# A change to a kernel

A Trainium2 kernel in raw Bass. Each change is traced through the code before it is run; then its result is given, and at the end why.

## The inputs

From the reference program:

~~~python
D_MODEL = 1024
BATCH = 1
SEQ = 256
DEPTH = 1
DEC_BATCH = 1
DEC_SEQ = 512
PAST_LEN = 128
EPS = 1e-6
NEG_INF = -1e30
N_Q_HEADS = 16
N_KV_HEADS = 4
Q_PER_KV = N_Q_HEADS // N_KV_HEADS
HEAD_DIM = 64
ATTN_WIDTH = N_Q_HEADS * HEAD_DIM
KV_WIDTH = N_KV_HEADS * HEAD_DIM
WINDOW = 128
ATTN_BLOCK = 128
ROPE_THETA = 10000.0
D_INNER = 2 * D_MODEL
SSM_HEAD_DIM = 64
N_SSM_HEADS = D_INNER // SSM_HEAD_DIM
N_SSM_GROUPS = 4
HEADS_PER_GROUP = N_SSM_HEADS // N_SSM_GROUPS
D_STATE = 128
BC_WIDTH = N_SSM_GROUPS * D_STATE
CONV_DIM = D_INNER + 2 * BC_WIDTH
CONV_W = 7
CHUNK = 128
N_EXPERT_GROUPS = 4
EXPERTS_PER_GROUP = 8
N_EXPERTS = N_EXPERT_GROUPS * EXPERTS_PER_GROUP
TOP_K = 2
D_EXPERT = 512
ROW_BLOCK = 128
PROJ_SIZES = (ATTN_WIDTH, KV_WIDTH, KV_WIDTH, D_INNER, CONV_DIM, N_SSM_HEADS, N_SSM_HEADS, D_MODEL, D_MODEL)
D_PROJ = sum(PROJ_SIZES)
kernel_name = 'hybrid_swa_ssd_hmoe_encoder'
~~~

The reference program's inputs, by name, type and shape:

~~~text
x_prompt: float32 [1, 256, 1024]
x_sample: float32 [1, 512, 1024]
norm_mix: float32 [1, 1024]
w_in: float32 [1, 1024, 8768]
q_norm: float32 [1, 64]
k_norm: float32 [1, 64]
attn_sink: float32 [1, 16]
conv_w: float32 [1, 7, 3072]
conv_b: float32 [1, 3072]
a_log_fwd: float32 [1, 32]
a_log_bwd: float32 [1, 32]
dt_bias_fwd: float32 [1, 32]
dt_bias_bwd: float32 [1, 32]
d_skip: float32 [1, 32]
ssm_norm: float32 [1, 2048]
w_out_attn: float32 [1, 1024, 1024]
w_out_ssm: float32 [1, 2048, 1024]
w_o: float32 [1, 1024, 1024]
norm_ffn: float32 [1, 1024]
w_router_group: float32 [1, 1024, 4]
b_router_group: float32 [1, 4]
w_router_expert: float32 [1, 1024, 32]
b_router_expert: float32 [1, 32]
w_gate: float32 [1, 32, 1024, 512]
w_up: float32 [1, 32, 1024, 512]
w_down: float32 [1, 32, 512, 1024]
~~~

## The kernel

This version passes the check below. Parts that the changes do not touch are left out, as marked.

~~~python
from contextlib import ExitStack, nullcontext
import concourse.bass as bass
import numpy as np
from concourse import mybir
F32 = mybir.dt.float32
I32 = mybir.dt.int32
F32R = mybir.dt.float32r
ALU = mybir.AluOpType
ACT = mybir.ActivationFunctionType
AX = mybir.AxisListType
P = 128
SEQS = (256, 512)
TOK = sum(SEQS)
NT = TOK // P
FIRST = (0, SEQS[0] // P)
TILES = tuple(n // P for n in SEQS)
D = 1024
KD = D // P
EPS = 1e-6
HQ, HKV, HD = 16, 4, 64
# ... lines 21 to 40 left out
NG, NE_G, NEXP = 4, 8, 32
DE = 512
KE = DE // P
CAP = 96
# ... lines 45 to 48 left out
BIG = 1e30
# ... lines 50 to 65 left out
C_R4 = 5 * P
C_R8 = C_R4 + NG
C_EC = C_R8 + NE_G
C_BLK = C_EC + NEXP
NBI = 16
C_NH = C_BLK + NBI
C_SLOT = C_NH + 1
C_TOK = C_SLOT + CAP
# ... lines 74 to 83 left out
R_DTB, R_ALOG, R_SKIP, R_SINK = 0, 64, 128, 160
R_BR = 176
R_FFN = R_BR + NG + NEXP
R_N = R_FFN + D
# ... lines 88 to 114 left out
def open_stage(core):
    nc, own = core.nc, ExitStack()
    def sb(name, shape, dt=F32):
        return own.enter_context(nc.sbuf_tensor(name, shape, dt))
    def sem(name):
        return own.enter_context(nc.semaphore(name))
    return own, sb, sem
def passing_semaphores(core):
    core.passing = []
    def sem(name):
        core.passing.append(core.nc.alloc_semaphore(name))
        return core.passing[-1]
# ... lines 127 to 137 left out
    last, n = None, len(lhs)
# ... lines 139 to 154 left out
    return act.activation(out, out, ACT.Exp, scale=-0.5)
# ... lines 156 to 163 left out
def norm_and_transpose(core):
    nc = core.nc
    own, sb, _ = open_stage(core)
    sem = passing_semaphores(core)
    LOADS = ((0, 1), (1, 1), (2, 2), (4, 2))
    AHEAD = 3
    with own:
# ... lines 171 to 173 left out
        rstd = sb("norm_rstd", [P, NT])
# ... lines 175 to 261 left out
def step_sizes(core):
    nc = core.nc
    own, sb, _ = open_stage(core)
    core.passed = core.passing
    sem = passing_semaphores(core)
    H2 = 2 * SH
    with own:
# ... lines 269 to 279 left out
        low_ok, sums_done, exp_in_ok, exp_ok, sumT_ok, sumT_out = (
# ... lines 281 to 284 left out
        with nc.Block() as block:
# ... lines 286 to 294 left out
            def _(pe):
                pe.wait_ge(w_low_ok, 1)
                weights = [(w_pair.high[:, k, :], w_pair.low[:, k, :]) for k in range(KD)]
# ... lines 298 to 347 left out
            def _(dve):
# ... lines 349 to 353 left out
                bias = core.row[:, R_DTB:R_DTB + H2].unsqueeze(1).to_broadcast([P, NT, H2])
# ... lines 355 to 442 left out
def ssd_groups(core):
    nc = core.nc
    own, sb, _ = open_stage(core)
    core.passed = core.passing
    sem = passing_semaphores(core)
# ... lines 448 to 459 left out
    with own:
# ... lines 461 to 478 left out
        tr_mm, tr_left, cb_mm, cb_ok = sem("ssd_tr_mm"), sem("ssd_tr_left"), sem("ssd_cb_mm"), sem("ssd_cb_ok")
        xend_ok, st_mm, st_ok, sum_ok = sem("ssd_xend_ok"), sem("ssd_st_mm"), sem("ssd_st_ok"), sem("ssd_sum_ok")
        sums_in = [sem(f"ssd_sums_in{u}") for u in range(NDEC)]
        diff_ok, capped, exp_ok, decay_ok, y_mm, y_ok = (
# ... lines 483 to 506 left out
        with nc.Block() as block:
# ... lines 508 to 689 left out
            def _(pool):
# ... lines 691 to 704 left out
                def directions(g, t):
                    pool.wait_ge(decay_ok, NT * g + t + 1)
                    both = decays[t % NDEC]
# ... lines 708 to 837 left out
def attention(core):
    nc = core.nc
    own, sb, _ = open_stage(core)
    core.passed = core.passing
    sem = passing_semaphores(core)
    NQT, NKT, NV = HQ * HD // P, HKV * HD // P, HKV * HD // P
# ... lines 844 to 848 left out
    MW = 5
# ... lines 850 to 854 left out
    for t, _ in GROUPS:
# ... lines 856 to 867 left out
    with own:
# ... lines 869 to 873 left out
        VX, SQ, SPREAD, K_COS = HKV * TOK, (HKV + NV) * TOK, (HKV + NV) * TOK + 4 * PT, (HKV + NV) * TOK + 6 * PT
# ... lines 875 to 877 left out
        spread = [part.rearrange("p (t n c) -> p t n c", t=2, n=HKV) for part in (buffers[:, SPREAD:K_COS], *square)]
# ... lines 879 to 881 left out
        mean, rstd, part = (sb(f"att_{n}", [P, NT, HKV, MW]) for n in ("mean", "rstd", "part"))
# ... lines 883 to 887 left out
        late_in, gain_in, v_in = sem("att_late_in"), sem("att_gain_in"), sem("att_v_in")
# ... lines 889 to 908 left out
        with nc.Block() as block:
            @block.sync
            def _(sp):
                def rows(at, n):
# ... lines 913 to 916 left out
                def swapped_queries(u):
                    tiles = slice(u * NQT // 2, (u + 1) * NQT // 2)
# ... lines 919 to 923 left out
                for u in range(2):
                    tiles = slice(u * NQT // 2, (u + 1) * NQT // 2)
# ... lines 926 to 937 left out
            def _(pe):
# ... lines 939 to 997 left out
                def values(g):
# ... lines 999 to 1060 left out
            def _(act):
# ... lines 1062 to 1098 left out
                def normed(g):
                    t, kv = GROUPS[g]
                    act.wait_ge(den_ok, g + 1)
                    for c in range(QPK):
                        h = QPK * kv + c
                        p = score[g % NSLOT][:, c, 1:1 + window(t)[1] * P]
                        last = act.activation(p, p, ACT.Copy, scale=den[:, t, h:h + 1])
                    last.then_inc(act_norm_ok, 1)
# ... lines 1107 to 1178 left out
            def _(dve):
# ... lines 1180 to 1230 left out
                def normed(g):
                    t, kv = GROUPS[g]
                    h = QPK * kv
                    dve.wait_ge(p_ok, QPK * g + QPK)
                    if g < ACT_NORMS:
                        dve.reciprocal(den[:, t, h:h + QPK], den[:, t, h:h + QPK]).then_inc(den_ok, 1)
                        return
                    dve.reciprocal(den[:, t, h:h + QPK], den[:, t, h:h + QPK])
                    dve.drain()
                    for c in range(QPK):
                        p = score[g % NSLOT][:, c, 1:1 + window(t)[1] * P]
                        last = dve.tensor_scalar(p, p, den[:, t, h + c:h + c + 1], None, ALU.mult)
                    last.then_inc(norm_ok, 1)
# ... lines 1244 to 1282 left out
def outputs(core):
    nc = core.nc
    own, sb, sem = open_stage(core)
    core.passed = core.passing
# ... lines 1287 to 1289 left out
    TILES_AT = {m: (m,) for m in range(CUT)} | {CUT + m: (CUT + 2 * m, CUT + 2 * m + 1) for m in range(CUT // 2)}
    MEAN_AT = max(TILES_AT) + 1
    with own:
        yb = [sb(f"ssm_yb{u}", [P, NT, P]) for u in range(2)]
        zs = [sb(f"ssm_zs{u}", [P, TOK]) for u in range(NZS)]
        square, total, rstd = sb("ssm_square", [P, TOK]), sb("ssm_total", [P, TOK]), sb("ssm_rstd", [P, TOK])
# ... lines 1296 to 1301 left out
        core.wo = core.right("mix_wo", [P, KD, D], core.mixer)
# ... lines 1303 to 1308 left out
        tr_mm, silu_ok, gated, high_ok, sq_ok, summed, y_ok = (
# ... lines 1310 to 1317 left out
        with nullcontext(core.block) as block:
# ... lines 1319 to 1376 left out
            def _(pe):
                def transposes(ct):
# ... lines 1379 to 1385 left out
                    last.then_inc(tr_mm, 1)
                def project(m):
# ... lines 1388 to 1392 left out
                    tiles = TILES_AT.get(m, ())
# ... lines 1394 to 1422 left out
            def _(act):
# ... lines 1424 to 1441 left out
                for m in range(3 * OUT):
# ... lines 1443 to 1448 left out
                    if m == MEAN_AT:
                        act.wait_ge(mean_ok, 1)
                        first_root(act, rstd[:, :], square[:, :]).then_inc(rstd_ok, 1)
# ... lines 1452 to 1456 left out
            def _(pool):
# ... lines 1458 to 1460 left out
                for m in range(3 * OUT):
                    for ct in TILES_AT.get(m, ()):
                        pool.wait_ge(sq_ok, ct + 1)
                        pool.tensor_tensor(total[:, :], total[:, :], square[:, :], ALU.add).then_inc(summed, 1)
# ... lines 1465 to 1467 left out
            def _(dve):
                def gating(ct):
                    dve.wait_ge(tr_mm, ct + 1)
# ... lines 1471 to 1476 left out
                def low(ct):
                    pair, k = y_pair(ct)
                    dve.wait_ge(high_ok, ct + 1)
                    dve.scalar_tensor_tensor(pair.low[:, k, :], zs[ct % NZS][:, :],
                                             core.feat[:, P_GSSM + ct:P_GSSM + ct + 1],
                                             pair.high[:, k, :].bitcast(F32), ALU.mult, ALU.subtract).then_inc(y_ok, 1)
                def evict(m):
# ... lines 1484 to 1499 left out
                    else:
# ... lines 1501 to 1510 left out
                        dve.tensor_tensor(merged[:, c, :], merged[:, c, :], g[:, :], ALU.add).then_inc(gates_used, 1)
                for k in range(KD):
                    dve.wait_ge(attn_high_ok, k + 1)
                    dve.tensor_tensor(attn.low[:, k, :], merged[:, k, :], attn.high[:, k, :].bitcast(F32),
                                      ALU.subtract).then_inc(attn_ok, 1)
                for m in range(3 * OUT):
# ... lines 1517 to 1527 left out
                    if m == MEAN_AT:
                        dve.wait_ge(mean_mm, 1)
                        for s in range(2):
                            last = dve.tensor_scalar(square[:, by_sequence(s)], core.bank[4 + s][:, 0:SEQS[s]], EPS,
                                                     None, ALU.add)
# ... lines 1533 to 1535 left out
def mix_and_route(core):
    nc = core.nc
    own, sb, sem = open_stage(core)
    NL = NG + NEXP
# ... lines 1540 to 1546 stand in the diff
        h2T = [sb(f"mix_h2T{u}", [P, KD, P]) for u in range(2)]
        logit = sb("r_logit", [P, NT, NL])
        g_exp, g_pick, cand4 = sb("r_g_exp", [P, NT, NG]), sb("r_g_pick", [P, NT, NG]), sb("r_cand4", [P, NT, NG])
        g_top, g_best, g_w = sb("r_g_top", [P, NT]), sb("r_g_best", [P, NT]), sb("r_g_w", [P, NT])
        spread = sb("r_spread", [P, NT, NG, NE_G])
        e_logit, cand8 = sb("r_e_logit", [P, NT, NE_G]), sb("r_cand8", [P, NT, NE_G])
        e_top, e_best = sb("r_e_top", [P, 2, NT]), sb("r_e_best", [P, NT])
        e_pick = sb("r_e_pick", [P, 2, NT, NE_G])
        ratio = sb("r_ratio", [P, NT])
        takes = core.takes
        both, before = sb("r_both", [P, NT, NEXP]), sb("r_before", [P, NT + 1, NEXP])
        ranks = sb("r_ranks", [P, 2, NT * NEXP])
        w_o_flat = wo[:, :, :].rearrange("p k n -> p (k n)")
        at_slot = w_o_flat[:, 0:2 * NT * CAP].rearrange("p (j s) -> p j s", s=CAP)
        of_expert = w_o_flat[:, 2 * NT * CAP:2 * NT * CAP + 4 * NT * NEXP].rearrange("p (j s) -> p j s", s=2 * NEXP)
        none = sb("r_none", [CAP, NEXP])
        w_high = [part for n in range(2) for part in (core.pair[n].high, core.pair[n].low)]
        w_low, m_pair = core.wo_low, core.m_pair
        x_in = [sem(f"mix_x_in{t}") for t in range(NT)]
        h2_out = [sem(f"mix_h2_out{u}") for u in range(2)]
# ... lines 1567 to 1573 stand in the diff
        exp_in_ok, exp_ok, both_ok, rank_mm, table_ok, table_mm, slots_ok = (
            sem(f"r_{n}") for n in ("exp_in_ok", "exp_ok", "both_ok", "rank_mm", "table_ok", "table_mm", "slots_ok"))
        with nullcontext(core.block) as block:
            @block.sync
            def _(sp):
                sp.wait_ge(core.gates_used, D // P)
                for t in range(NT):
# ... lines 1581 to 1586 stand in the diff
                for t in range(NT):
                    if t == NT - 2:
                        sp.wait_ge(m_low_ok, NT)
                        for c in range(3, CHUNKS):
# ... lines 1591 to 1595 left out
                    sp.wait_ge(h2_ok, t + 1)
                    sp.dma_start(core.h2_rows[t * P:(t + 1) * P, :], h2[t % 2][:, :]).then_inc(h2_out[t % 2], 16)
# ... lines 1598 to 1604 left out
            def _(pe):
                def mix(t):
                    if t >= 2:
                        pe.wait_ge(x1_ok, t - 1)
                    pe.wait_ge(m_low_ok, t + 1)
                    for k in range(KD):
# ... lines 1611 to 1613 left out
                        for j in range(2):
                            out = core.bank[(2 * t + j) % 4][:, :]
                            columns = slice(k % 2 * D + j * 512, k % 2 * D + (j + 1) * 512)
                            pe.matmul(out, high, w_high[k // 2][:, columns], start=(k == 0), stop=False)
                            pe.matmul(out, high, w_low[:, k, j * 512:(j + 1) * 512], start=False, stop=False)
# ... lines 1619 to 1625 stand in the diff
                            pe.wait_ge(tr_free, n - 1)
# ... lines 1627 to 1658 stand in the diff
                    if t >= 2:
                        act.wait_ge(mm, t - 1)
                    act.activation(m_pair[t % 2].high[:, :, :], core.mergedT[:, :, t * P:(t + 1) * P], ACT.Copy).then_inc(m_high_ok, 1)
                act.wait_ge(core.gates_used, D // P)
                merged_high(0)
                for k in range(KD):
                    if k % 2 == 0:
                        act.wait_ge(core.wo_in[k // 2], 16)
                    act.activation(w_high[k // 2][:, k % 2 * D:(k % 2 + 1) * D], wo[:, k, :], ACT.Copy)\
                        .then_inc(w_high_ok, 1)
                merged_high(1)
                for t in range(NT):
                    act.wait_ge(x1_ok, t + 1)
                    if t >= 2:
                        act.wait_ge(h2_out[t % 2], 16 * (t // 2))
                    act.activation(h2[t % 2][:, :], x[:, t, :], ACT.Square, scale=D ** -0.5,
# ... lines 1675 to 1678 left out
                    for j in range(2):
                        n = 2 * t + j
                        act.wait_ge(tr_mm, n + 1)
                        if t >= 2 and j == 0:
                            act.wait_ge(r_mm, t - 1)
                        act.activation(h2T[t % 2][:, 4 * j:4 * j + 4, :],
                                       core.bank[4 + n % 2][:, :].rearrange("p (k t) -> p k t", k=4),
# ... lines 1686 to 1694 stand in the diff
                for u in range(2):
                    pool.memset(core.e_x[u][:, :], 0.0)
                def merged_low(t):
                    pool.wait_ge(m_high_ok, t + 1)
                    pool.tensor_tensor(m_pair[t % 2].low[:, :, :], core.mergedT[:, :, t * P:(t + 1) * P],
                                       m_pair[t % 2].high[:, :, :].bitcast(F32), ALU.subtract).then_inc(m_low_ok, 1)
                for t in range(2):
                    merged_low(t)
                for t in range(NT):
                    pool.wait_ge(mean_ok, t + 1)
                    rsqrt(core, pool, rstd[:, t:t + 1], mean[:, t:t + 1]).then_inc(rstd_ok, 1)
# ... lines 1706 to 1714 left out
            def _(dve):
                for k in range(KD):
                    dve.wait_ge(w_high_ok, k + 1)
# ... lines 1718 to 1802 stand in the diff
                                         ALU.add, ALU.add).then_inc(slots_ok, 1)
                then(dve.tensor_copy(core.slot_weight[:, :], core.bank[5][0:CAP, NEXP:2 * NEXP]))
                then(dve.tensor_scalar(none[:, :], token, SEQS[0] + 1.0, NO_ROW, ALU.is_lt, ALU.mult))
                dve.scalar_tensor_tensor(core.slot_late[:, :], token, -1.0 - SEQS[0], none[:, :], ALU.add, ALU.add)
# ... lines 1807 to 1812 left out
def lower_early(dve, core, c):
    dve.wait_ge(core.e_high_ok, c + 1)
    dve.tensor_tensor(core.pair[c].low[:, :], core.raw[c], core.pair[c].high[:, :].bitcast(F32),
                      ALU.subtract).then_inc(core.e_low_ok, 1)
# ... lines 1817 to 1827 left out
def load_chunk(sp, core, e, u, c):
    into = CHUNKS * u + c
    name, k = (("w_gate", KD), ("w_up", KD), ("w_down", KE))[c // 2]
    rows = core.expert_rows(name, e, k)[:, (c % 2) * (k // 2):(c % 2 + 1) * (k // 2), :]
    sp.dma_start(core.raw[into].rearrange("p (k n) -> p k n", k=k // 2), rows).then_inc(core.raw_in[into], 16)
def experts(core):
    nc = core.nc
    own, sb, sem = open_stage(core)
# ... lines 1836 to 1839 left out
    def down(e, c, last=False):
# ... lines 1841 to 1843 left out
    with own:
# ... lines 1845 to 1851 left out
        blocks, owner = sb("e_blocks", [P, NBI, NEXP]), sb("e_owner", [P, NBI + 1])
# ... lines 1853 to 1864 left out
        def lower_chunk(dve, n, at, u, c):
            dve.wait_ge(high_ok, at + 1)
            dve.tensor_tensor(pair[n].low[:, :], core.raw[CHUNKS * u + c], pair[n].high[:, :].bitcast(F32),
                              ALU.subtract).then_inc(low_ok, 1)
        def multiply(pe, n, at, lhs, k0, ks, outs, first, last):
            pe.wait_ge(low_ok, at + 1)
            width = len(outs) * 512
# ... lines 1872 to 1904 left out
        def pe_down(pe, e, u, n, last=False):
# ... lines 1906 to 1917 left out
        def act_out(act, e, u, i, last=False):
# ... lines 1919 to 1946 left out
        def dve_rows(dve, e, u):
            for j in range(2):
                dve.wait_ge(xh_ok, 2 * e + j + 1)
                k = slice(4 * j, 4 * j + 4)
                dve.tensor_tensor(xT[u].low[:, k, :],
                                  core.bank[TURN + j][:, 0:4 * CAP].rearrange("p (k r) -> p k r", k=4),
                                  xT[u].high[:, k, :].bitcast(F32), ALU.subtract).then_inc(xl_ok, 1)
        def dve_expert(dve, e, u, first=False, last=False):
# ... lines 1955 to 1971 left out
            dve.tensor_tensor(hT[u].low[:, :, :], core.bank[ACT_T][:, 0:KE * CAP].rearrange("p (k r) -> p k r", k=KE),
                              hT[u].high[:, :, :].bitcast(F32), ALU.subtract).then_inc(hl_ok, 1)
# ... lines 1974 to 1976 left out
        def sp_expert(sp, e, u, first=False):
# ... lines 1978 to 1982 left out
        def pool_expert(pool, e):
# ... lines 1984 to 1989 left out
            for rows, out, n in ((core.slot_row, core.out[0], SEQS[0]), (core.slot_late, core.out[1], SEQS[1])):
                pool.indirect_dma_start(
                    out=out[0, :, :], out_offset=bass.IndirectOffsetOnAxis(ap=rows[:, e:e + 1], axis=0),
                    in_=y[e % 2][:, :], in_offset=None,
                    bounds_check=n - 1, oob_is_err=False, compute_op=ALU.add).then_inc(y_out[e % 2], 16)
        def overflows(dve):
            def then(*_):
                dve.drain()
            then(dve.tensor_scalar(over[:, :], core.counts[:, :], float(CAP), None, ALU.is_gt))
            for n in range(2, NBLK):
                then(dve.scalar_tensor_tensor(over[:, :], core.counts[:, :], float(n * CAP), over[:, :],
                                              ALU.is_gt, ALU.add))
            then(dve.tensor_copy(until[0][:, :], over[:, :]))
            n, step = 0, 1
            while step < NEXP:
                a, b = until[n % 2], until[(n + 1) % 2]
                then(dve.tensor_copy(b[:, 0:step], a[:, 0:step]),
                     dve.tensor_tensor(b[:, step:NEXP], a[:, step:NEXP], a[:, 0:NEXP - step], ALU.add))
                n, step = n + 1, 2 * step
            until_all = until[n % 2]
            then(dve.tensor_tensor(core.shift[:, :], until_all[:, :], over[:, :], ALU.subtract))
            then(dve.tensor_scalar(core.shift[:, :], core.shift[:, :], float(CAP), float(-CAP), ALU.mult, ALU.add))
            wide = [P, NBI, NEXP]
            then(dve.tensor_tensor(blocks[:, :, :], until_all[:, :].unsqueeze(1).to_broadcast(wide),
                                   core.const[:, C_BLK:C_BLK + NBI].unsqueeze(2).to_broadcast(wide), ALU.is_le))
            then(dve.tensor_reduce(owner[:, 0:NBI], blocks[:, :, :], AX.X, ALU.add))
            then(dve.tensor_scalar(owner[:, 0:NBI], owner[:, 0:NBI], float(NEXP - 1), None, ALU.min),
                 dve.tensor_copy(owner[:, NBI:NBI + 1], until_all[:, NEXP - 1:NEXP]))
            dve.tensor_copy(core.overflow[:, :], owner[0:1, :])
        LAST = NEXP // 2 - 1
        END = [slot(0, c) for c in range(2)]
        with nullcontext(core.block) as block:
            @block.sync
            def _(sp):
                for c in range(EARLY, 4):
# ... lines 2025 to 2066 left out
            @block.vector
            def _(dve):
                dve_rows(dve, 0, 0)
                for c in range(EARLY, 4):
# ... lines 2071 to 2082 stand in the diff
    with own:
        wg, wu = sb("o_wg", [P, KD, DE]), sb("o_wu", [P, KD, DE])
        wd = sb("o_wd", [P, KE, D])
        h2, total = sb("o_h2", [P, NT, D]), sb("o_total", [P, NT, D])
# ... lines 2087 to 2093 left out
        y = sb("o_y", [CAP, D])
        rows_in, loaded, take_ok, x_mm, xt_ok, give_tr, give_ok, gate_up_mm, silu_ok, act_ok, down_mm, y_ok = (
            sem(f"o_{n}") for n in ("rows_in", "loaded", "take_ok", "x_mm", "xt_ok", "give_tr", "give_ok",
                                    "gate_up_mm", "silu_ok", "act_ok", "down_mm", "y_ok"))
        out_mm, out_ok, all_ok, stored = (sem(f"o_{n}") for n in ("out_mm", "out_ok", "all_ok", "stored"))
        OUTS = 2 * NT
        def each_block(eng, body, opening=None, closing=None):
            there = eng.value_load(core.overflow[0:1, NBI:NBI + 1], min_val=0, max_val=NOV)
            with eng.If(there > 0):
                if opening:
                    opening()
                with eng.Fori(0, NOV) as b:
                    with eng.If(there > b):
# ... lines 2107 to 2109 left out
        with nullcontext(core.block) as block:
            @block.sync
            def _(sp):
                def opening():
                    sp.dma_start(h2[:, :, :], core.h2_rows[0:TOK, :].rearrange("(t p) d -> p t d", p=P)).then_inc(rows_in, 16)
                    for t in range(NT):
                        sp.dma_start(total[:, t, :], core.out_tile(t)).then_inc(rows_in, 16)
                def body(b):
                    e = sp.value_load(core.overflow[0:1, bass.ds(b, 1)], min_val=0, max_val=NEXP - 1)
# ... lines 2119 to 2169 left out
            def _(dve):
                def opening():
                    wide = [P, 2 * NT, NEXP]
# ... lines 2173 to 2185 left out
                def body(b):
                    wide = [P, 2 * NT, CAP]
# ... lines 2188 to 2211 left out
                    for n in range(OUTS):
# ... lines 2213 to 2215 left out
                        dve.tensor_tensor(half, half, core.bank[n % 2][:, :], ALU.add).then_inc(out_ok, 1)
# ... lines 2217 to 2231 left out
def build(nc, d, out_prompt, out_sample, stages=None):
    core = Core()
    core.nc, core.d = nc, d
    core.out = (out_prompt, out_sample)
# ... lines 2236 to 2240 left out
    core.x_tile = lambda t: tile_rows((d["x_prompt"], d["x_sample"]), t)
    core.out_tile = lambda t: tile_rows(core.out, t)
    core.w_in = w_in
    core.w_in_cols = lambda col, width: w_in[:, :, bass.ds(col, width)]
    w_out_ssm = d["w_out_ssm"].rearrange("o (f k p) n -> (o p) f k n", p=P, f=2)
    w_out_attn = d["w_out_attn"].rearrange("o (k p) n -> (o p) k n", p=P)
    def piece_source(n):
# ... lines 2248 to 2250 left out
        columns = slice(c * P, (c + 1) * P)
        return w_out_ssm[:, f - 1, :, columns] if f else w_out_attn[:, :, columns]
    core.piece_source = piece_source
    core.y_ssd = nc.dram_tensor("y_ssd", (TOK, DI), F32, kind="Internal").ap()
    core.h2_rows = nc.dram_tensor("h2_rows", (TOK, D), F32, kind="Internal").ap()
    core.projected = nc.dram_tensor("projected", (SIDE_TILES * P, TOK), F32, kind="Internal").ap()
    core.halves = nc.dram_tensor("halves", (D, TOK), F32, kind="Internal").ap()
    core.sums = [nc.dram_tensor(f"decay_sums{u}", (SH, TOK), F32, kind="Internal").ap() for u in range(2)]
    core.expert_rows = lambda name, e, k: (d[name].rearrange("o e (p k) n -> (o e) p k n", k=k)
                                           [bass.ds(e, 1), :, :, :].rearrange("e p k n -> (e p) k n"))
    core.expert_cols = lambda name, e: (d[name].rearrange("o e (k p) n -> (o e) p k n", p=P)
                                        [bass.ds(e, 1), :, :, :].rearrange("e p k n -> (e p) k n"))
    with ExitStack() as life:
        def sb(name, shape, dt=F32, of=life):
            return of.enter_context(nc.sbuf_tensor(name, shape, dt))
        def right(name, shape, of, dt=F32):
            return of.enter_context(nc.sbuf_tensor(name, shape, dt, side="right"))
        core.const, core.feat, core.row = sb("const", [P, C_LATE]), sb("feat", [P, P_N]), sb("row", [P, R_FFN])
        core.rank, core.weight = sb("rank", [P, 2 * NT]), sb("weight", [P, 2 * NT])
        core.takes = sb("takes", [P, 2, NT, NEXP])
        core.counts, core.shift = sb("counts", [P, NEXP]), sb("shift", [P, NEXP])
        core.slot_row, core.slot_weight = sb("slot_row", [CAP, NEXP], I32), sb("slot_weight", [CAP, NEXP])
        core.slot_late = sb("slot_late", [CAP, NEXP], I32)
        core.overflow = sb("overflow", [1, NBI + 1], I32)
        core.x1_out = life.enter_context(nc.semaphore("x1_out"))
        core.bank = [life.enter_context(nc.psum_tensor(f"bank{n}", [P, 512], F32)) for n in range(8)]
        core.ident, core.upper, core.lower, core.strict, core.ones = (
            core.const[:, c:c + P] for c in (C_ID, C_UP, C_LO, C_SU, C_ONE))
        core.piece_sems = ([life.enter_context(nc.semaphore(f"piece_loaded{u}")) for u in range(RING)],
                           *(life.enter_context(nc.semaphore(f"piece_{n}")) for n in ("rounded", "split", "done")))
        core.wo_in = [life.enter_context(nc.semaphore(f"wo_in{j}")) for j in range(4)]
        core.gates_used = life.enter_context(nc.semaphore("out_gates_used"))
        core.params_in = life.enter_context(nc.semaphore("params_in"))
        core.w_dt_in = life.enter_context(nc.semaphore("w_dt_in"))
        with ExitStack() as moe:
            with ExitStack() as mixer:
                with ExitStack() as projections:
                    core.pieces = Pieces(core, lambda *args: sb(*args, of=projections))
                    with ExitStack() as normed:
                        core.h = Pair(lambda *args: sb(*args, of=normed), "h", [P, KD, TOK])
                        scan = normed.enter_context(ExitStack())
                        steps = scan.enter_context(ExitStack())
# ... lines 2293 to 2321 left out
                core.raw_in = [life.enter_context(nc.semaphore(f"e_raw_in{c}")) for c in range(2 * CHUNKS)]
                core.pair = [Pair(lambda *args: sb(*args, of=moe), f"e_w{n}", [P, CHUNK_COLS]) for n in range(EARLY)]
                core.e_x = [sb(f"e_x{u}", [CAP, D], of=moe) for u in range(2)]
                core.e_x_in = [life.enter_context(nc.semaphore(f"e_x_in{u}")) for u in range(2)]
                core.e_high_ok, core.e_low_ok = (life.enter_context(nc.semaphore(f"e_{n}")) for n in ("high_ok", "low_ok"))
# ... lines 2327 to 2332 left out
def kernel(**inputs):
# ... lines 2334 to 2361 left out
    outs = [nc.dram_tensor(f"out_{n}", (1, s, D), F32, kind="ExternalOutput").ap() for n, s in enumerate(SEQS)]
# ... lines 2363 to 2365 left out
~~~

## The check

Each version is built for the chip and then run in the instruction-level simulator with its race detector on. The run must end, and the outputs must be finite and agree with the reference within bounds. A version can fail by a data race, a semaphore race, a deadlock, NaN or inf, wrong values, a read of memory that it has not written, or a refusal by the build. The simulator fills memory that was never written with NaN and refuses most reads of bytes that still belong to an earlier tile.

## Change 1, to the kernel above

~~~diff
--- before.py
+++ after.py
@@ -1540,7 +1540,9 @@
     with own:
         wo = core.wo
         wr = sb("mix_wr", [P, KD, NL])
-        gain_ffn = sb("mix_gain", [P, D])
+        gain_ffn, gain_k = sb("mix_gain", [P, D]), sb("mix_gain_k", [P, KD])
+        EARLY_T = NT - 2
+        BATCHES = ((0, EARLY_T), (EARLY_T, NT))
         x = core.x1
         mean, rstd = sb("mix_mean", [P, NT]), sb("mix_rstd", [P, NT])
         h2 = [sb(f"mix_h2_{u}", [P, D]) for u in range(2)]
@@ -1567,7 +1569,7 @@
         wo_in = core.wo_in
         w_high_ok, w_low_ok, m_high_ok, m_low_ok = (
             sem(f"mix_{n}") for n in ("w_high_ok", "w_low_ok", "m_high_ok", "m_low_ok"))
-        wr_in, gain_in = sem("mix_wr_in"), sem("mix_gain_in")
+        wr_in, gain_in, wr_ok = sem("mix_wr_in"), sem("mix_gain_in"), sem("mix_wr_ok")
         mm, x1_ok, mean_ok, rstd_ok, h2_ok, tr_mm, tr_free, r_mm = (
             sem("mix_mm"), sem("mix_x1_ok"), sem("mix_mean_ok"),
             sem("mix_rstd_ok"), sem("mix_h2_ok"), sem("mix_tr_mm"), sem("mix_tr_free"), sem("mix_r_mm"))
@@ -1581,6 +1583,8 @@
                     sp.dma_start(x[:, t, :], core.x_tile(t)).then_inc(x_in[t], 16)
                 sp.dma_start(gain_ffn[:, :], core.d["rows"][R_FFN:R_N].partition_broadcast(P)).then_inc(gain_in, 16)
                 sp.dma_start(wr[:, :, :], core.d["router"].rearrange("(k p) n -> p k n", p=P)).then_inc(wr_in, 16)
+                sp.dma_start(gain_k[:, :], core.d["rows"][R_FFN:R_N].rearrange("(k p) -> p k", p=P),
+                             allow_slow_non_contiguous=True).then_inc(wr_in, 16)
                 sp.wait_ge(w_low_ok, KD)
                 for c in range(3):
                     load_chunk(sp, core, 0, 0, c)
@@ -1619,7 +1623,7 @@
                             last = pe.matmul(out, low, w_high[k // 2][:, columns], start=False, stop=(k == KD - 1))
                     last.then_inc(mm, 1)
                 def route(t):
-                    pe.wait_ge(h2_ok, t + 1)
+                    pe.wait_ge(x1_ok, t + 1)
                     for j in range(2):
                         n = 2 * t + j
                         if n >= 2:
@@ -1627,32 +1631,44 @@
                         for c in range(4):
                             k = 4 * j + c
                             last = pe.transpose(core.bank[4 + n % 2][:, c * P:(c + 1) * P],
-                                                h2[t % 2][:, k * P:(k + 1) * P], core.ident)
+                                                x[:, t, k * P:(k + 1) * P], core.ident)
                         last.then_inc(tr_mm, 1)
                     pe.wait_ge(tr_free, 2 * t + 2)
                     if t == 0:
-                        pe.wait_ge(wr_in, 16)
+                        pe.wait_ge(wr_ok, 1)
                     for k in range(KD):
                         last = pe.matmul(core.bank[6][:, t * NL:(t + 1) * NL], h2T[t % 2][:, k, :], wr[:, k, :],
                                          start=(k == 0), stop=(k == KD - 1))
                     last.then_inc(r_mm, 1)
+                def ranks_of(t0, t1):
+                    pe.wait_ge(both_ok, 1 if t0 == 0 else 2)
+                    columns = slice(t0 * NEXP, t1 * NEXP)
+                    pe.matmul(core.bank[7][:, columns], core.strict, both[:, t0:t1, :].rearrange("p t e -> p (t e)"),
+                              start=True, stop=False)
+                    last = pe.matmul(core.bank[7][:, columns], core.ones,
+                                     before[:, t0:t1, :].rearrange("p t e -> p (t e)"), start=False, stop=True)
+                    if t1 == NT:
+                        last = pe.matmul(core.bank[7][:, NT * NEXP:(NT + 1) * NEXP], core.ones, before[:, NT, :],
+                                         start=True, stop=True)
+                    last.then_inc(rank_mm, 1)
+                def slots_of(t0, t1):
+                    pe.wait_ge(table_ok, 1 if t0 == 0 else 2)
+                    for t in range(t0, t1):
+                        for n in range(2):
+                            last = pe.matmul(core.bank[5][0:CAP, 0:2 * NEXP], at_slot[:, n * NT + t, :],
+                                             of_expert[:, n * NT + t, :], start=(t == 0 and n == 0),
+                                             stop=(t == NT - 1 and n == 1))
+                    last.then_inc(table_mm, 1)
                 mix(0)
                 for t in range(NT):
                     if t + 1 < NT:
                         mix(t + 1)
+                    if t == NT - 1:
+                        ranks_of(*BATCHES[0])
                     route(t)
-                pe.wait_ge(both_ok, 1)
-                pe.matmul(core.bank[7][:, 0:NT * NEXP], core.strict, both[:, :, :].rearrange("p t e -> p (t e)"),
-                          start=True, stop=False)
-                pe.matmul(core.bank[7][:, 0:NT * NEXP], core.ones, before[:, 0:NT, :].rearrange("p t e -> p (t e)"),
-                          start=False, stop=True)
-                pe.matmul(core.bank[7][:, NT * NEXP:(NT + 1) * NEXP], core.ones, before[:, NT, :],
-                          start=True, stop=True).then_inc(rank_mm, 1)
-                pe.wait_ge(table_ok, 1)
-                for j in range(2 * NT):
-                    last = pe.matmul(core.bank[5][0:CAP, 0:2 * NEXP], at_slot[:, j, :], of_expert[:, j, :],
-                                     start=(j == 0), stop=(j == 2 * NT - 1))
-                last.then_inc(table_mm, 1)
+                slots_of(*BATCHES[0])
+                for work in (ranks_of, slots_of):
+                    work(*BATCHES[1])
             @block.scalar
             def _(act):
                 def merged_high(t):
@@ -1686,9 +1702,10 @@
                                        ACT.Copy).then_inc(tr_free, 1)
                 for c in range(EARLY):
                     round_early(act, core, c)
-                act.wait_ge(exp_in_ok, 1)
-                act.activation(g_exp[:, :, :], g_exp[:, :, :], ACT.Exp)
-                act.activation(ratio[:, :], ratio[:, :], ACT.Exp).then_inc(exp_ok, 1)
+                for n, (t0, t1) in enumerate(BATCHES):
+                    act.wait_ge(exp_in_ok, n + 1)
+                    act.activation(g_exp[:, t0:t1, :], g_exp[:, t0:t1, :], ACT.Exp)
+                    act.activation(ratio[:, t0:t1], ratio[:, t0:t1], ACT.Exp).then_inc(exp_ok, 1)
             @block.gpsimd
             def _(pool):
                 pool.wait_ge(core.gates_used, D // P)
@@ -1718,85 +1735,115 @@
                     dve.tensor_tensor(w_low[:, k, :], wo[:, k, :],
                                       w_high[k // 2][:, k % 2 * D:(k % 2 + 1) * D].bitcast(F32),
                                       ALU.subtract).then_inc(w_low_ok, 1)
-                for t in range(NT):
+                def then(*_):
+                    dve.drain()
+                def residual(t):
                     dve.wait_ge(mm, t + 1)
                     dve.wait_ge(x_in[t], 16)
                     for j in range(2):
                         half = x[:, t, j * 512:(j + 1) * 512]
                         last = dve.tensor_tensor(half, core.bank[(2 * t + j) % 4][:, :], half, ALU.add)
                     last.then_inc(x1_ok, 1)
+                def normed(t):
                     dve.wait_ge(rstd_ok, t + 1)
                     if t == 0:
                         dve.wait_ge(gain_in, 16)
-                    if t >= 2:
-                        dve.wait_ge(tr_mm, 2 * t - 2)
                     dve.scalar_tensor_tensor(h2[t % 2][:, :], x[:, t, :], rstd[:, t:t + 1],
                                              gain_ffn[:, :], ALU.mult, ALU.mult).then_inc(h2_ok, 1)
-                def then(*_):
-                    dve.drain()
                 def pick(out, values, peak, order, cand, best):
-                    n = values.shape[-1]
-                    wide = [P, NT, n]
+                    tiles, n = values.shape[-2:]
+                    wide = [P, tiles, n]
                     then(dve.tensor_tensor(cand, values, peak.unsqueeze(2).to_broadcast(wide), ALU.is_equal))
                     then(dve.tensor_tensor(cand, cand, order.unsqueeze(1).to_broadcast(wide), ALU.mult))
                     then(dve.tensor_reduce(best, cand, AX.X, ALU.max))
                     then(dve.tensor_tensor(out, cand, best.unsqueeze(2).to_broadcast(wide), ALU.is_equal))
-                dve.wait_ge(r_mm, NT)
-                bias = core.row[:, R_BR:R_BR + NL].unsqueeze(1).to_broadcast([P, NT, NL])
-                then(dve.tensor_tensor(logit[:, :, :],
-                                       core.bank[6][:, 0:NT * NL].rearrange("p (t n) -> p t n", t=NT), bias, ALU.add))
-                group = logit[:, :, 0:NG]
-                then(dve.tensor_reduce(g_top[:, :], group, AX.X, ALU.max))
-                pick(g_pick[:, :, :], group, g_top[:, :], core.const[:, C_R4:C_R4 + NG], cand4[:, :, :], g_best[:, :])
-                then(dve.tensor_tensor(g_exp[:, :, :], group, g_top[:, :].unsqueeze(2).to_broadcast([P, NT, NG]),
-                                       ALU.subtract))
-                wide = [P, NT, NG, NE_G]
-                then(dve.tensor_tensor(spread[:, :, :, :],
-                                       logit[:, :, NG:NL].rearrange("p t (g e) -> p t g e", g=NG),
-                                       g_pick[:, :, :].unsqueeze(3).to_broadcast(wide), ALU.mult))
-                then(dve.tensor_reduce(e_logit[:, :, :], spread[:, :, :, :].rearrange("p t g e -> p t e g"),
-                                       AX.X, ALU.add))
-                for n in range(2):
-                    then(dve.tensor_reduce(e_top[:, n, :], e_logit[:, :, :], AX.X, ALU.max))
-                    pick(e_pick[:, n], e_logit[:, :, :], e_top[:, n, :], core.const[:, C_R8:C_R8 + NE_G],
-                         cand8[:, :, :], e_best[:, :])
-                    then(dve.tensor_tensor(takes[:, n].rearrange("p t (g e) -> p t g e", g=NG),
-                                           g_pick[:, :, :].unsqueeze(3).to_broadcast(wide),
-                                           e_pick[:, n].unsqueeze(2).to_broadcast(wide), ALU.mult))
-                    if n == 0:
-                        then(dve.scalar_tensor_tensor(e_logit[:, :, :], e_pick[:, 0], -BIG, e_logit[:, :, :],
-                                                      ALU.mult, ALU.add))
-                dve.tensor_tensor(ratio[:, :], e_top[:, 1, :], e_top[:, 0, :], ALU.subtract).then_inc(exp_in_ok, 1)
-                then(dve.tensor_tensor(both[:, :, :], takes[:, 0], takes[:, 1], ALU.add),
-                     dve.memset(before[:, 0, :], 0.0))
+                def choices(t0, t1):
+                    ts, n = slice(t0, t1), t1 - t0
+                    dve.wait_ge(r_mm, t1)
+                    then(dve.tensor_tensor(logit[:, ts, :],
+                                           core.bank[6][:, t0 * NL:t1 * NL].rearrange("p (t n) -> p t n", t=n),
+                                           rstd[:, ts].unsqueeze(2).to_broadcast([P, n, NL]), ALU.mult))
+                    then(dve.tensor_tensor(logit[:, ts, :], logit[:, ts, :],
+                                           core.row[:, R_BR:R_BR + NL].unsqueeze(1).to_broadcast([P, n, NL]), ALU.add))
+                    group = logit[:, ts, 0:NG]
+                    then(dve.tensor_reduce(g_top[:, ts], group, AX.X, ALU.max))
+                    pick(g_pick[:, ts, :], group, g_top[:, ts], core.const[:, C_R4:C_R4 + NG], cand4[:, ts, :],
+                         g_best[:, ts])
+                    then(dve.tensor_tensor(g_exp[:, ts, :], group, g_top[:, ts].unsqueeze(2).to_broadcast([P, n, NG]),
+                                           ALU.subtract))
+                    wide = [P, n, NG, NE_G]
+                    then(dve.tensor_tensor(spread[:, ts, :, :],
+                                           logit[:, ts, NG:NL].rearrange("p t (g e) -> p t g e", g=NG),
+                                           g_pick[:, ts, :].unsqueeze(3).to_broadcast(wide), ALU.mult))
+                    then(dve.tensor_reduce(e_logit[:, ts, :], spread[:, ts, :, :].rearrange("p t g e -> p t e g"),
+                                           AX.X, ALU.add))
+                    for c in range(2):
+                        then(dve.tensor_reduce(e_top[:, c, ts], e_logit[:, ts, :], AX.X, ALU.max))
+                        pick(e_pick[:, c, ts], e_logit[:, ts, :], e_top[:, c, ts], core.const[:, C_R8:C_R8 + NE_G],
+                             cand8[:, ts, :], e_best[:, ts])
+                        then(dve.tensor_tensor(takes[:, c, ts].rearrange("p t (g e) -> p t g e", g=NG),
+                                               g_pick[:, ts, :].unsqueeze(3).to_broadcast(wide),
+                                               e_pick[:, c, ts].unsqueeze(2).to_broadcast(wide), ALU.mult))
+                        if c == 0:
+                            then(dve.scalar_tensor_tensor(e_logit[:, ts, :], e_pick[:, 0, ts], -BIG, e_logit[:, ts, :],
+                                                          ALU.mult, ALU.add))
+                    dve.tensor_tensor(ratio[:, ts], e_top[:, 1, ts], e_top[:, 0, ts], ALU.subtract).then_inc(exp_in_ok, 1)
+                    then(dve.tensor_tensor(both[:, ts, :], takes[:, 0, ts], takes[:, 1, ts], ALU.add))
+                    if t0 == 0:
+                        then(dve.memset(before[:, 0, :], 0.0))
+                    for t in range(t0, t1):
+                        last = dve.tensor_tensor(before[:, t + 1, :], before[:, t, :], both[:, t, :], ALU.add)
+                        if t + 1 < t1:
+                            dve.drain()
+                    last.then_inc(both_ok, 1)
+                    dve.drain()
+                def weights(n, t0, t1):
+                    ts, pairs = slice(t0, t1), [P, t1 - t0, NEXP]
+                    for c in range(2):
+                        dve.tensor_tensor(of_expert[:, c * NT + t0:c * NT + t1, 0:NEXP], takes[:, c, ts],
+                                          core.const[:, C_TOK + t0:C_TOK + t1].unsqueeze(2).to_broadcast(pairs), ALU.mult)
+                    dve.wait_ge(exp_ok, n + 1)
+                    then(dve.tensor_reduce(g_w[:, ts], g_exp[:, ts, :], AX.X, ALU.add))
+                    then(dve.scalar_tensor_tensor(g_w[:, ts], ratio[:, ts], 1.0, g_w[:, ts], ALU.add, ALU.mult))
+                    then(dve.reciprocal(core.weight[:, ts], g_w[:, ts]))
+                    then(dve.tensor_tensor(core.weight[:, NT + t0:NT + t1], core.weight[:, ts], ratio[:, ts], ALU.mult))
+                    for c in range(2):
+                        dve.tensor_tensor(of_expert[:, c * NT + t0:c * NT + t1, NEXP:2 * NEXP], takes[:, c, ts],
+                                          core.weight[:, c * NT + t0:c * NT + t1].unsqueeze(2).to_broadcast(pairs), ALU.mult)
+                def slots_at(n, t0, t1):
+                    ts, width = slice(t0, t1), (t1 - t0) * NEXP
+                    columns = slice(t0 * NEXP, t1 * NEXP)
+                    dve.wait_ge(rank_mm, n + 1)
+                    then(dve.tensor_tensor(ranks[:, :, columns], takes[:, :, ts, :].rearrange("p n t e -> p n (t e)"),
+                                           core.bank[7][:, columns].unsqueeze(1).to_broadcast([P, 2, width]), ALU.mult))
+                    for c in range(2):
+                        last = dve.tensor_reduce(core.rank[:, c * NT + t0:c * NT + t1],
+                                                 ranks[:, c, columns].rearrange("p (t e) -> p t e", e=NEXP), AX.X, ALU.add)
+                    dve.drain()
+                    slots = [P, t1 - t0, CAP]
+                    for c in range(2):
+                        last = dve.tensor_tensor(
+                            at_slot[:, c * NT + t0:c * NT + t1, :],
+                            core.const[:, C_SLOT:C_SLOT + CAP].unsqueeze(1).to_broadcast(slots),
+                            core.rank[:, c * NT + t0:c * NT + t1].unsqueeze(2).to_broadcast(slots), ALU.is_equal)
+                    last.then_inc(table_ok, 1)
+                dve.wait_ge(wr_in, 32)
+                for k in range(KD):
+                    last = dve.tensor_scalar(wr[:, k, :], wr[:, k, :], gain_k[:, k:k + 1], None, ALU.mult)
+                last.then_inc(wr_ok, 1)
                 for t in range(NT):
-                    last = dve.tensor_tensor(before[:, t + 1, :], before[:, t, :], both[:, t, :], ALU.add)
-                    if t + 1 < NT:
-                        dve.drain()
-                last.then_inc(both_ok, 1)
-                pairs = [P, 2 * NT, NEXP]
-                taken = takes[:, :, :, :].rearrange("p n t e -> p (n t) e")
-                then(dve.tensor_tensor(of_expert[:, :, 0:NEXP], taken,
-                                       core.const[:, C_TOK:C_TOK + 2 * NT].unsqueeze(2).to_broadcast(pairs), ALU.mult))
-                dve.wait_ge(exp_ok, 1)
-                then(dve.tensor_reduce(g_w[:, :], g_exp[:, :, :], AX.X, ALU.add))
-                then(dve.scalar_tensor_tensor(g_w[:, :], ratio[:, :], 1.0, g_w[:, :], ALU.add, ALU.mult))
-                then(dve.reciprocal(core.weight[:, 0:NT], g_w[:, :]))
-                then(dve.tensor_tensor(core.weight[:, NT:2 * NT], core.weight[:, 0:NT], ratio[:, :], ALU.mult))
-                then(dve.tensor_tensor(of_expert[:, :, NEXP:2 * NEXP], taken,
-                                       core.weight[:, :].unsqueeze(2).to_broadcast(pairs), ALU.mult))
-                dve.wait_ge(rank_mm, 1)
-                then(dve.tensor_tensor(ranks[:, :, :], takes[:, :, :, :].rearrange("p n t e -> p n (t e)"),
-                                       core.bank[7][:, 0:NT * NEXP].unsqueeze(1).to_broadcast([P, 2, NT * NEXP]),
-                                       ALU.mult))
-                then(dve.tensor_reduce(core.rank[:, :], ranks[:, :, :].rearrange("p n (t e) -> p (n t) e", e=NEXP),
-                                       AX.X, ALU.add))
-                slots = [P, 2 * NT, CAP]
-                dve.tensor_tensor(at_slot[:, :, :], core.const[:, C_SLOT:C_SLOT + CAP].unsqueeze(1).to_broadcast(slots),
-                                  core.rank[:, :].unsqueeze(2).to_broadcast(slots), ALU.is_equal).then_inc(table_ok, 1)
+                    residual(t)
+                    normed(t)
+                    if t == EARLY_T:
+                        choices(*BATCHES[0])
+                for n, (t0, t1) in enumerate(BATCHES):
+                    if n:
+                        choices(t0, t1)
+                    weights(n, t0, t1)
+                    slots_at(n, t0, t1)
                 dve.tensor_copy(core.counts[:, :], core.bank[7][:, NT * NEXP:(NT + 1) * NEXP])
                 lower_early(dve, core, 0)
-                dve.wait_ge(table_mm, 1)
+                dve.wait_ge(table_mm, 2)
                 token = core.bank[5][0:CAP, 0:NEXP]
                 then(dve.tensor_scalar(none[:, :], token, 0.0, NO_ROW, ALU.is_equal, ALU.mult))
                 dve.scalar_tensor_tensor(core.slot_row[:, :], token, -1.0, none[:, :],
@@ -2071,12 +2118,12 @@
                     lower_chunk(dve, c, c, 0, c)
                 dve_expert(dve, 0, 0, first=True)
                 dve_expert(dve, 1, 1)
-                overflows(dve)
                 with dve.Fori(1, LAST) as i:
                     for u in range(2):
                         dve_expert(dve, 2 * i + u, u)
                 dve_expert(dve, NEXP - 2, 0)
                 dve_expert(dve, NEXP - 1, 1, last=True)
+                overflows(dve)
 def overflow_blocks(core):
     nc = core.nc
     own, sb, sem = open_stage(core)
~~~

### Trace

1. The hunks in order.
   - Buffers: adds `gain_k` [128, 8] (32 bytes per partition), `EARLY_T` = 4 and `BATCHES` = ((0,4),(4,6)).
   - Semaphores: adds `wr_ok`.
   - SP: a second DMA on `wr_in`, filling `gain_k`.
   - PE `route`: transposes `x[:, t]`, not `h2`, into banks 4 and 5. The `wr_in` wait becomes `wr_ok`. Bank 6 columns are unchanged.
   - PE rank and slot matmuls: banks 7 and 5 in two batches, with `both_ok`, `table_ok`, `rank_mm` and `table_mm` counted to 2.
   - ACT: two exponent batches on `exp_in_ok` and `exp_ok`.
   - DVE: scales `wr`, drops the `tr_mm` wait, runs `choices`, `weights` and `slots_at` per batch, and waits for `table_mm` 2.
   - `experts`: `overflows(dve)` moves from after expert 1 to after expert 31.

2. Router weights. Both DMAs add 16 to `wr_in`, and its printed wait is `dve.wait_ge(wr_in, 32)`. 32 is reachable only when both have landed, as the Trainium skill's DMA page requires of a full count. `(k p) -> p k` puts row k*128+p at [p, k], matching the `wr` layout. DVE then scales eight [128, 36] slices in place, each by a legal [P, 1] scalar, and `wr_ok` rises on the last. PE waits `wr_ok` 1 at t=0. SP issues both loads before its `w_low_ok` wait, so DVE cannot starve.

3. Algebra. The old product was (x·rstd·gain) @ wr. The new one is x @ (gain·wr), multiplied by `rstd[:, ts]` with the token on the partition, before the bias. Row scaling commutes, so the values agree. `rstd` for t=0..3 is complete because `normed(4)` waited `rstd_ok` 5. Batch 1 comes after `normed(5)`.

4. The removed `tr_mm` wait. Does anything still read `h2` when it is overwritten? PE no longer reads it. The store does: ACT waits `h2_out[t % 2]` at 16*(t//2) before its Square into `h2[t % 2]`. DVE's write follows by `mean_ok`, Pool and `rstd_ok`. For t=4 the wait is 32, the stores of tiles 0 and 2. Closed by that ACT wait. PE's read of `x` is covered by `x1_ok` t+1, raised after both halves of the residual.

5. Progress. PE order is mix(0), mix(1), route(0), ..., mix(4), route(3), mix(5), route(4), ranks_of(0,4), route(5), slots_of(0,4), ranks_of(4,6), slots_of(4,6). DVE runs residual(4), normed(4), then `choices(0,4)`, which waits `r_mm` 4, raised by route(3). That needs only `x1_ok` 4 and ACT's copies. `ranks_of(0,4)` needs `both_ok` 1, which `choices` raises without needing PE again. ACT's batch 0 needs `exp_in_ok` 1, and batch 1 comes from a `choices` after `slots_at(0)`. No cycle appears in the printed waits.

6. Batch arithmetic. Batch 0 writes `before[1..4]` after the memset of `before[0]`, and PE reads `before[0:4]`. Batch 1 reads `before[4]` and writes 5 and 6. PE reads 4, 5 and 6 after `both_ok` 2. Counts go to bank 7 columns 192:224. Tile tokens now use `C_TOK + t` for both choices, the same token for either choice. In bank 5 the group starts at t=0, n=0 and stops at t=5, n=1. The matmuls between go to bank 7, so `has_written` in bank 5 is not cleared.

7. Bank 7. Does PE write columns 128:224 while DVE reads 0:128? `ranks_of(4,6)` follows `slots_of(0,4)`, which waits `table_ok` 1, raised after DVE's bank 7 read in `slots_at(0)`. Ordered. Bank 5's last ACT read is covered by `pe.wait_ge(tr_free, 2 * t + 2)` = 12 in route(5).

8. Bank 6. `choices(0,4)` reads `core.bank[6][:, 0:144]` once `r_mm` is 4. Next on PE are mix(5) and then route(4), which writes `core.bank[6][:, 144:180]`. The matmul's printed waits are `x1_ok` 5 and `tr_free` 10. The first DVE signal after that read is `exp_in_ok` and then `both_ok`, and PE takes `both_ok` only at t=5, before route(5). So route(4) and the DVE read are unordered in the same bank and all four quadrants. The Trainium skill's PSUM page says a TensorE write with a VectorE read there is a collision even at disjoint columns, and advises guarding by bank. The bytes are disjoint and mix(5)'s 48 matmuls lie between, so an actual overlap in time is unlikely. A check by bank would report it, a check by bytes would not.

9. The moved `overflows`. It writes `core.overflow` with `dve.tensor_copy(core.overflow[:, :], owner[0:1, :])`, with neither an increment nor a drain after. Readers are in `each_block`: `there = eng.value_load(core.overflow[0:1, NBI:NBI + 1], ...)`, on each engine that calls it, and in SP's `body`, which loads `core.overflow[0:1, bass.ds(b, 1)]`. Before, experts 2 to 31 on DVE followed the write, and their increments (`xl_ok`, `hl_ok`, `low_ok`) carried it to the others. Now the last DVE increment of the expert stage precedes the write.

10. Can another edge close it? No instruction in `overflows` has a `then_inc`, so no semaphore wait in an omitted line could be met by that write's own completion. DVE's own load follows the copy without a printed drain, and the Trainium skill's VectorE page says that same-engine order does not make a read after write safe. Other engines finish their expert work on increments raised before `overflows` starts, and it runs some twenty drained operations, so an early load is likely. A barrier between the stages would order it. Both `experts` and `overflow_blocks` use `with nullcontext(core.block) as block`, which itself closes no block. The lines in `build` that open `core.block` and call the stages are left out, so a barrier cannot be ruled out, though the shared name speaks against one.

11. Within `overflows` itself, `counts` is written once in `mix_and_route`, and `shift` is not read by any printed expert line. The later position changes no value there.

12. Weighing. The routing split is sound in values, counts and progress. Two unordered pairs remain: PE's route(4) against DVE's read of bank 6, met first but disjoint in bytes, and the late write of `core.overflow` against the `value_load` on each engine, DVE's own included, which is on the same bytes. The second fails on every schedule unless an unprinted barrier or signal separates the stages. Both are data races. If both were closed, by byte-wise checking and a barrier, the version would pass. The forecast is a data race.

Verdict before the run: it fails with a data race (chance of passing: 30 in 100).

### Result

The version failed with a data race.

~~~text
PsumBankConflict: PSUM bank conflict (core 0): PE WRITE(bank6) and the earlier DVE READ(bank6) both use PSUM bank 6, partitions 0-31, and nothing orders them: the earlier instruction is DVE instruction #972 and engine PE is only synchronized with DVE instructions through #970.
Prior Instruction I-11333 : DVE TensorTensor wait:S[mix_r_mm]>=4 out=[dt.float32@r_logit_set:[[216, 128], [1, 144]]] in=[dt.float32@bank6_set:[[512, 128], [1, 144]], dt.float32@mix_rstd_set:[[6, 128], [1, 4], [0, 36]]] op=AluOpType.mult 
Current Instruction I-11089 :  PE Matmult wait:S[mix_tr_free]>=10 out=[dt.float32@bank6_set+144:[[512, 128], [1, 36]]] in=[dt.float32@mix_wr_set:[[288, 128], [1, 36]], dt.float32@mix_h2T0_set:[[1024, 128], [1, 128]]] start_tensor_calc=True stop_tensor_calc=False tile_size=(128, 128) tile_position=(0, 0) 
~~~

## Trying a fix

Step 8 found this: DVE #972 reads bank 6 columns 0:144, PE's route(4) Matmult writes at +144 knowing DVE only through #970. Taking `both_ok` before route(4) orders them. Steps 9 and 10 name the same slip on `core.overflow`; one semaphore closes that.

~~~diff
--- before.py
+++ after.py
@@ -1664,5 +1664,5 @@
                     if t + 1 < NT:
                         mix(t + 1)
-                    if t == NT - 1:
+                    if t == EARLY_T:
                         ranks_of(*BATCHES[0])
                     route(t)
@@ -2063,5 +2063,5 @@
             then(dve.tensor_scalar(owner[:, 0:NBI], owner[:, 0:NBI], float(NEXP - 1), None, ALU.min),
                  dve.tensor_copy(owner[:, NBI:NBI + 1], until_all[:, NEXP - 1:NEXP]))
-            dve.tensor_copy(core.overflow[:, :], owner[0:1, :])
+            dve.tensor_copy(core.overflow[:, :], owner[0:1, :]).then_inc(core.overflow_ok, 1)
         LAST = NEXP // 2 - 1
         END = [slot(0, c) for c in range(2)]
@@ -2146,4 +2146,5 @@
         OUTS = 2 * NT
         def each_block(eng, body, opening=None, closing=None):
+            eng.wait_ge(core.overflow_ok, 1)
             there = eng.value_load(core.overflow[0:1, NBI:NBI + 1], min_val=0, max_val=NOV)
             with eng.If(there > 0):
@@ -2328,4 +2329,5 @@
         core.wo_in = [life.enter_context(nc.semaphore(f"wo_in{j}")) for j in range(4)]
         core.gates_used = life.enter_context(nc.semaphore("out_gates_used"))
+        core.overflow_ok = life.enter_context(nc.semaphore("overflow_ok"))
         core.params_in = life.enter_context(nc.semaphore("params_in"))
         core.w_dt_in = life.enter_context(nc.semaphore("w_dt_in"))
~~~

`both_ok` 1 follows the bank 6 read, and `choices(0,4)` needs only mix(4) and route(3) from PE, so waiting before route(4) makes no cycle. `overflow_ok` orders the late write and its scratch before every load and buffer reuse. Risks: one more semaphore, left-out waits, and routing ties changed by rounding. A pass is likelier than not. Chance of passing: 74 in 100.

The patched version passed the check.

The run confirms both patches together, not on a chip; neither was run alone. Taking `both_ok` at `EARLY_T` cures the bank 6 fault but adds more order than needed: `both_ok` ends all of `choices(0,4)`, so route(4), its transposes included, no longer overlaps the rest of that batch. The forecast's "every load and buffer reuse" holds for the printed `value_load` lines; for buffers it rests partly on left-out lines.

## Why change 1 failed

The rule is the check's, and the Trainium skill's PSUM page agrees: a TensorE write and a VectorE read of one bank and quadrant need an order between them even at disjoint columns. In `mix_and_route` the kernel before the change read bank 6 once, after `dve.wait_ge(r_mm, NT)`, when every router matmul was done. On a chip an overlap would raise `PSUM_COLLISION` and corrupt the read; whether the two meet in time was not run.

The trace in hindsight. Step 8 decided it, and the result settles its doubt: this check goes by bank and partitions (the message names bank 6, partitions 0-31), not by bytes. Step 12 ranked the `core.overflow` pair as the more certain fault; the first run stopped earlier and the patched version orders that pair, so it was never run by itself. Steps 9, 10 and 12 rested there on left-out lines: the stage opening, a possible barrier, and the tail of `dve_expert`. "some twenty drained operations" in step 10 depends on `NBLK`, which is not printed, and step 8's "unlikely" is a guess at timing. Step 6's equal tokens rest on the left-out contents of `core.const`. Step 3's "the values agree" holds in exact arithmetic; in fp32 the moved scaling changes the rounding.

To carry over. When a single read of a PSUM bank after all matmuls is split into batches, check that each later matmul into the same quadrants of that bank waits for the earlier batch's read, whatever the columns, or give the batches different banks.
